# A change to a kernel

A Trainium2 kernel in Tile. Each change is traced through the code before it is run; then its result is given, and at the end why.

## The inputs

From the reference program:

~~~python
D_MODEL = 1024
BATCH = 1
SEQ = 1024
DEPTH = 1
PLE_DIM = 256
RMS_EPS = 1e-6
RET_HEADS = 8
RET_HEAD_DIM = 64
RET_WIDTH = RET_HEADS * RET_HEAD_DIM
RET_CHUNK = 128
RET_GN_EPS = 1e-5
ROPE_BASE = 10000.0
RWKV_HEADS = 8
RWKV_HEAD_DIM = 64
RWKV_WIDTH = RWKV_HEADS * RWKV_HEAD_DIM
DECAY_LORA = 64
AAA_LORA = 64
GATE_LORA = 128
RWKV_GN_EPS = 64e-5
L2_EPS = 1e-12
PEER_HEADS = 8
PEER_N_KEYS = 128
PEER_N_EXPERTS = PEER_N_KEYS * PEER_N_KEYS
PEER_QUERY_DIM = 256
PEER_HALF = PEER_QUERY_DIM // 2
PEER_TOPK = 16
PEER_TOKEN_BLOCK = 128
RET_SIZES = (RET_WIDTH, RET_WIDTH, RET_WIDTH, RET_WIDTH)
RWKV_SIZES = (RWKV_WIDTH, RWKV_WIDTH, RWKV_WIDTH, DECAY_LORA, AAA_LORA, GATE_LORA)
GATE_SIZES = (D_MODEL, D_MODEL)
RET_COLS = sum(RET_SIZES)
RWKV_COLS = sum(RWKV_SIZES)
GATE_COLS = sum(GATE_SIZES)
IN_COLS = RET_COLS + RWKV_COLS + GATE_COLS
kernel_name = 'hybrid_retention_rwkv7_peer_block'
~~~

The reference program's inputs, by name, type and shape:

~~~text
x: float32 [1, 1024, 1024]
p: float32 [1, 1, 1024, 256]
g_mix: float32 [1, 1024]
w_in: float32 [1, 1024, 5888]
ret_gn_g: float32 [1, 512]
rwkv_mu: float32 [1, 1792]
rwkv_w0: float32 [1, 512]
rwkv_w_up: float32 [1, 64, 512]
rwkv_a0: float32 [1, 512]
rwkv_a_up: float32 [1, 64, 512]
rwkv_g_up: float32 [1, 128, 512]
rwkv_k_k: float32 [1, 512]
rwkv_k_a: float32 [1, 512]
rwkv_r_k: float32 [1, 8, 64]
rwkv_gn_g: float32 [1, 512]
rwkv_gn_b: float32 [1, 512]
w_ret_br: float32 [1, 512, 1024]
w_rwkv_br: float32 [1, 512, 1024]
w_o: float32 [1, 1024, 1024]
g_ffn: float32 [1, 1024]
w_pq: float32 [1, 1024, 2048]
peer_sub_keys: float32 [1, 8, 2, 128, 128]
peer_u: float32 [1, 16384, 1024]
peer_v: float32 [1, 16384, 1024]
g_ple: float32 [1, 1024]
w_ple_gate: float32 [1, 1024, 1024]
w_ple_up: float32 [1, 256, 1024]
g_final: float32 [1024]
~~~

## The kernel

This version passes the check below. Parts that the changes do not touch are left out, as marked.

~~~python
import math
from contextlib import ExitStack
import numpy as np
import concourse.bass as bass
import concourse.tile as tile
from concourse import mybir
F32 = mybir.dt.float32
F16 = mybir.dt.float16
F32R = mybir.dt.float32r
BF16 = mybir.dt.bfloat16
I32 = mybir.dt.int32
U32 = mybir.dt.uint32
AF = mybir.ActivationFunctionType
ALU = mybir.AluOpType
AX = mybir.AxisListType
PSUM = bass.MemoryType.PSUM
P = 128
D = 1024
S = 1024
T = 256
NB = T // 128
NC = T // 64
NP = S // T
KAPPA = math.exp(-0.5)
LOWEST = -3.0e38
RET0, RWKV0, GATE0 = 0, 2048, 3840
def _blockdiag(b):
    z = np.zeros((128, 128), np.float32)
    z[:64, :64] = b
    z[64:, 64:] = b
    return z
def make_consts():
    parts, off = [], {}
    def add(name, a):
        off[name] = (sum(p.shape[1] for p in parts), a.shape[1])
        parts.append(np.ascontiguousarray(a, np.float32))
    i = np.arange(128)
    t = np.arange(64)
    one = np.ones((64, 64), np.float32)
    add("ident", np.eye(128))
    add("iota", np.tile(np.arange(128)[None], (128, 1)))
    persistent = sum(p.shape[1] for p in parts)
    gam = 1.0 - 2.0 ** (-5.0 - np.arange(8))
    add("rdec", np.repeat(gam ** 128, 64).reshape(4, 128).T)
    add("i2", np.vstack([np.eye(64)] * 2))
    add("bones", _blockdiag(one))
    add("hsel", np.repeat(np.eye(2), 64, 0))
    add("cent", _blockdiag(np.eye(64) - 1.0 / 64))
    add("scanm", np.tile((np.arange(256) % 64 != 0)[None], (128, 1)))
    def lvl(l):
        return ((t[:, None] // (2 * l) == t[None, :] // (2 * l))
                & (t[:, None] % (2 * l) >= l) & (t[None, :] % (2 * l) < l)).astype(np.float32)
    masks = sum(p.shape[1] for p in parts)
    add("causT", i[:, None] <= i[None, :])
    lt = (t[None, :] < t[:, None])
    add("mAM", np.vstack([np.hstack([one, lt])] * 2))
    le = (t[:, None] <= t[None, :])
    add("mBN", np.vstack([np.hstack([one, le])] * 2))
    add("mBase", np.vstack([np.hstack([one, one]), np.hstack([one, le])]))
    for l in (1, 2, 4, 8, 16, 32):
        add(f"lvl{l}", _blockdiag(lvl(l)))
# ... lines 62 to 69 left out
    rot = cs.transpose(0, 1, 3, 2, 4).reshape(S, 4 * 256).astype(f4)
    return np.concatenate(parts, 1), off, (persistent, masks), rot
VEC = [("g_mix", 8), ("g_ffn", 8), ("g_ple", 8), ("rwkv_mu", 14), ("rwkv_w0", 4), ("rwkv_a0", 4),
       ("rwkv_k_k", 4), ("rwkv_k_a", 4), ("rwkv_r_k", 4), ("rwkv_gn_g", 4), ("rwkv_gn_b", 4)]
VOFF = {}
# ... lines 75 to 78 left out
NVEC = _o
def bcast_rows(ap, n):
    return bass.AP(tensor=ap.tensor, offset=ap.offset, ap=[[0, P], [1, n]])
class Builder:
    def __init__(self, ctx, tc, ins, out, off, npers, dbg=None):
        self.ctx, self.tc, self.nc = ctx, tc, tc.nc
        self.i, self.out, self.off, (self.npers, self.nmask) = ins, out, off, npers
        self.dbg = dbg or {}
        self.uid = 0
        self.ph = "s"
    def nm(self, s):
        self.uid += 1
        return f"{self.ph}.{s}_{self.uid}"
    def dump(self, key, ap, dst_slice=None):
        if key in self.dbg:
            d = self.dbg[key]
            self.nc.sync.dma_start(d if dst_slice is None else dst_slice(d), ap)
    def setup(self):
        nc, tc = self.nc, self.tc
        self.q = nc.scalar if self.cfg["mq"] else nc.sync
        self.cp = self.ctx.enter_context(tc.tile_pool(name="cp", bufs=1))
        cp = self.cp
        self.cpers = cp.tile([P, self.npers], F32, name="cpers")
        self.q.dma_start(self.cpers, self.i["c_misc"][:, :self.npers])
        self.ident = self.cpers[:, 0:128]
        self.iota = self.cpers[:, 128:256]
        self.iota16 = cp.tile([P, 16], F16, name="iota16")
        nc.vector.tensor_copy(self.iota16, self.iota[:, 0:16])
        self.iota8 = cp.tile([P, 128, 8], BF16, name="iota8")
        nc.vector.tensor_copy(self.iota8, self.iota[:, :, None].to_broadcast([P, 128, 8]))
        self.vt = cp.tile([P, NVEC], F32, name="vt")
        self.rw_state = cp.tile([64, 4, 128], F32, name="rw_state")
        self.ret_state = cp.tile([P, 4, 128], F32, name="ret_state")
        nc.vector.memset(self.rw_state, 0.0)
        nc.vector.memset(self.ret_state, 0.0)
        self.omu = cp.tile([P, 14], F32, name="omu")
        self.zlast = cp.tile([P, 14], F32, name="zlast")
        nc.vector.memset(self.zlast, 0.0)
        self.oka = cp.tile([P, 4], F32, name="oka")
        self.x1d = tc.dram_tile([S, D], F32, name="x1d")
        self.h2d = tc.dram_tile([S, D], F32, name="h2d")
        self.idsd = tc.dram_tile([S, 128], I32, name="idsd")
        self.gated = tc.dram_tile([S, 128], F32, name="gated")
        self.wd = tc.dram_tile([S, 128], F32, name="wd")
        self.x2d = tc.dram_tile([S, D], F32, name="x2d")
# ... lines 124 to 128 left out
        self.skd = tc.dram_tile([P, 16, 128], F32, name="skd")
        self.ijd = tc.dram_tile([P, 2, S], F32, name="ijd")
    def v(self, name, k=0):
        c = VOFF[name] + k
        return self.vt[:, c:c + 1]
    def const(self, name):
        o, n = self.off[name]
        if o >= self.nmask:
            return self.cmask[:, o - self.nmask:o - self.nmask + n]
        return self.cmix[:, o - self.npers:o - self.npers + n]
    def open_mixers(self):
        nc, tc = self.nc, self.tc
        mctx = self.mctx = ExitStack()
        def pool(name, bufs, **kw):
            return mctx.enter_context(tc.tile_pool(name=name, bufs=bufs, **kw))
        self.mc = pool("mc", 1)
        self.wk = pool("wk", 2)
        self.ps = pool("psmm", 4, space=PSUM)
        self.pt = self.pf
        self.pb = (2, 2, 2)
        self.stm = 0
        ncols = self.i["c_misc"].shape[1]
        self.cmix = self.mc.tile([P, self.nmask - self.npers], F32, name="cmix")
        self.q.dma_start(self.cmix, self.i["c_misc"][:, self.npers:self.nmask])
        self.cmask = self.mc.tile([P, ncols - self.nmask], BF16, name="cmask")
# ... lines 154 to 172 left out
        for k in range(2):
            RB1 = mc.tile([P, NC, 256], F32, name=f"RB1_{k}")
            RB2 = mc.tile([P, NC, 256], F32, name=f"RB2_{k}")
            for t in (RB1, RB2):
                nc.gpsimd.memset(t[:, :, 0:128], 0.0)
                nc.vector.tensor_copy(t[:, :, 128:192], i2[:, None, :].to_broadcast([P, NC, 64]))
            self.opsets.append((RB1, RB2))
        skr = self.i["peer_sub_keys"][0].rearrange("h c k d -> k (h c) d")
        for q in range(4):
# ... lines 182 to 187 left out
            st = self.st([P, 4, 128], "M")
            nc.scalar.copy(st.rearrange("p a b -> p (a b)"), pt)
            self.q.dma_start(self.skd[:, q * 4:q * 4 + 4, :], st)
    def flat(self, name):
        ap = self.i[name]
        n = 1
        for s_ in ap.shape:
            n *= s_
        return bass.AP(tensor=ap.tensor, offset=ap.offset, ap=[[1, n]])
    def mm(self):
        return self.ps.tile([P, 512], F32, tag="mm", name=self.nm("mm"), bufs=self.pb[0])
    def pr(self):
        return self.ps.tile([P, 512], F32, tag=f"pr{self.stm}", name=self.nm("pr"), bufs=self.pb[1])
    def st(self, shape, tag, dtype=F32):
        return self.wk.tile(shape, dtype, tag=f"{tag}{self.stm}", name=self.nm(tag), bufs=1)
    def pf(self):
        return self.ps.tile([P, 512], F32, tag="pf", name=self.nm("pf"), bufs=self.pb[2])
    def weights(self, src):
        nc, wp = self.nc, self.wp
        kc, n = src.shape[0] // P, src.shape[1]
        size, braw, bhi = self.wcfg
        step = min(kc, size // n)
        out = []
        for k0 in range(0, kc, step):
            raw = wp.tile([P, size], F32, tag="raw", name=self.nm("raw"), bufs=braw)
            hi = wp.tile([P, size], F32R, tag="whi", name=self.nm("whi"), bufs=bhi)
            lo = wp.tile([P, size], F32R, tag="wlo", name=self.nm("wlo"), bufs=bhi)
            rv, hv, lv = (t[:, :step * n].rearrange("p (k n) -> p k n", k=step) for t in (raw, hi, lo))
            nc.sync.dma_start(rv, src[k0 * P:(k0 + step) * P, :].rearrange("(k p) n -> p k n", p=P))
            with self.tc.high_priority():
                nc.scalar.copy(hv, rv)
                nc.vector.tensor_sub(lv, rv, hv)
            out += [(hv[:, k], lv[:, k]) for k in range(step)]
        return out
    def plain(self, src):
        kc, n = src.shape[0] // P, src.shape[1]
        size, bufs = self.wcfg[:2]
        step = min(kc, size // n)
        out = []
        for k0 in range(0, kc, step):
            raw = self.wp.tile([P, size], F32, tag="raw", name=self.nm("raw"), bufs=bufs)
            rv = raw[:, :step * n].rearrange("p (k n) -> p k n", k=step)
            self.nc.sync.dma_start(rv, src[k0 * P:(k0 + step) * P, :].rearrange("(k p) n -> p k n", p=P))
            out += [rv[:, k] for k in range(step)]
        return out
    def mm4(self, out, terms):
        for j, (l, r) in enumerate(terms):
            self.nc.tensor.matmul(out, l, r, start=(j == 0), stop=(j == len(terms) - 1))
    def mm3(self, out, terms):
        n = len(terms)
        for j, (lh, ll, rh, rl) in enumerate(terms):
            self.nc.tensor.matmul(out, lh, rh, start=(j == 0), stop=False)
            self.nc.tensor.matmul(out, lh, rl, start=False, stop=False)
            self.nc.tensor.matmul(out, ll, rh, start=False, stop=(j == n - 1))
    def rstd(self, x, eps=1e-6, n=D):
        nc, pool = self.nc, self.npool
        junk = pool.tile([P, D], BF16, tag="stage", name=self.nm("junk"), bufs=3 if pool is self.h1 else 1)
        st = pool.tile([P, 2], F32, tag="st", name=self.nm("st"), bufs=4)
        nc.scalar.activation(junk, x, AF.Square, accum_out=st[:, 0:1])
        nc.vector.tensor_scalar(st[:, 0:1], st[:, 0:1], 1.0 / n, eps, op0=ALU.mult, op1=ALU.add)
        self.rsqrt(st[:, 1:2], st[:, 0:1], pool=pool)
        return st[:, 1:2]
    def rsqrt(self, y, x, wide=None, pool=None):
        V = self.nc.vector
        n = x.shape[-1]
        t = pool.tile([P, n], F32, tag=f"rsq{n}", name=self.nm("rsq"), bufs=2) if pool else self.st([P, n], f"rsq{n}")
        V.tensor_scalar(y.bitcast(I32), x.bitcast(I32), -0.5, 1597463007.0, op0=ALU.mult, op1=ALU.add)
        for step in range(3):
            V.tensor_mul(t, x, y)
            V.scalar_tensor_tensor(t, t, -0.5, y, op0=ALU.mult, op1=ALU.mult)
            if wide is None or step < 2:
                V.scalar_tensor_tensor(y, t, 1.5, y, op0=ALU.add, op1=ALU.mult)
            else:
                sh = list(wide.shape)
                V.scalar_tensor_tensor(wide, t[:, :, None].to_broadcast(sh), 1.5, y[:, :, None].to_broadcast(sh),
                                       op0=ALU.add, op1=ALU.mult)
    def to_T(self, xs, gname, hi, lo):
        nc = self.nc
        for kc in range(8):
            pt = self.mm()[:, :T]
            for tb in range(NB):
                nc.tensor.transpose(pt[:, tb * 128:(tb + 1) * 128], xs[tb][:, kc * 128:(kc + 1) * 128], self.ident)
            g = self.v(gname, kc)
            nc.scalar.activation(hi[:, kc, :], pt, AF.Copy, scale=g)
            nc.vector.scalar_tensor_tensor(lo[:, kc, :], pt, g, hi[:, kc, :], op0=ALU.mult, op1=ALU.subtract)
    def project(self, t0, n):
        self.ph = f"P{t0}"
        nc, h1 = self.nc, self.h1
        self.t0, self.n = t0, n
        self.chunk = n if n <= 512 else n // 2
        hT = [h1.tile([P, 8, n], F32R, tag=f"hT{k}", name=self.nm("hT")) for k in range(2)]
        self.rgn = h1.tile([P, 512], F32, tag="rgn", name=self.nm("rgn"))
        self.q.dma_start(self.rgn, bcast_rows(self.flat("ret_gn_g"), 512))
        self.lora = h1.tile([P, 512], F32, tag="lora", name=self.nm("lora"))
        self.q.dma_start(self.lora[0:64], self.i["rwkv_w_up"][0])
        self.q.dma_start(self.lora[64:128], self.i["rwkv_a_up"][0])
        self.gup = h1.tile([P, 512], F32, tag="gup", name=self.nm("gup"))
        self.q.dma_start(self.gup, self.i["rwkv_g_up"][0])
        for b2 in range(n // T):
            xs = []
            for tb in range(NB):
                self.stm = tb
                x = self.st([P, D], "FQ")
                r0 = t0 + b2 * T + tb * 128
                self.q.dma_start(x, self.i["x"][0, r0:r0 + 128, :])
                r = self.rstd(x)
# ... lines 294 to 297 left out
    def columns(self, w):
        for c0 in range(0, self.n, self.chunk):
            tt = slice(c0, c0 + self.chunk)
            pz = self.mm()[:, :self.chunk]
            self.mm3(pz, [(*w[kc], self.hT[0][:, kc, tt], self.hT[1][:, kc, tt]) for kc in range(8)])
            yield slice(self.t0 + c0, self.t0 + c0 + self.chunk), pz
    def stage(self, bufs=3):
        return self.h1.tile([P, 512], F32, tag="stage", name=self.nm("stage"), bufs=bufs)
    def project_rwkv(self):
        self.ph = f"Pw{self.t0}"
# ... lines 308 to 340 left out
    def project_gates(self, cts):
        self.ph = f"Pg{self.t0}"
        nc = self.nc
        w_in = self.i["w_in"][0]
        for ct in cts:
            w = self.weights(w_in[:, GATE0 + ct * 128:GATE0 + ct * 128 + 128])
            for tt, pz in self.columns(w):
                o = self.stage()[:, :self.chunk]
                nc.scalar.activation(o, pz, AF.Sigmoid)
                self.q.dma_start(self.gd[ct % 8, :, ct // 8, tt], o)
    def project_ret(self, cts):
        self.ph = f"Pr{self.t0}"
        nc, wk, hT = self.nc, self.wk, self.hT
        w_in = self.i["w_in"][0]
        for ct in cts:
            w = self.weights(w_in[:, ct * 256:ct * 256 + 256])
            cs = slice(ct * 256, ct * 256 + 256)
            for tb in range(self.n // 128):
# ... lines 359 to 363 left out
                if ct < 4:
                    rt = self.h1.tile([P, 2, 128], F32, tag="rot", name=self.nm("rot"), bufs=2)
# ... lines 366 to 382 left out
    def retention(self, hf):
        self.ph = f"T{hf}"
        nc = self.nc
        R = self.ret_state
        for tb in range(NB):
# ... lines 388 to 453 left out
    def rwkv(self, hf):
        for p in range(4):
            self.rwkv_pair(hf, p)
    def rwkv_pair(self, hf, p):
        self.ph = f"R{hf}{p}"
# ... lines 459 to 461 left out
        V = nc.vector
        tt = slice(hf * T, hf * T + T)
        def wT(tag):
            return self.st([P, T], tag)
        def c3(ap):
            return ap.rearrange("p (c t) -> p c t", c=NC)
        def load(j, tag):
            t = wT(tag)
            self.q.dma_start(t, self.zsd[j, p, :, tt])
            return t
        zr, zk, zv, cs, a = (load(j, t) for j, t in enumerate(("zr", "zkk", "zvv", "cs", "aa")))
        V.tensor_tensor_scan(cs, self.const("scanm"), cs, 0.0, op0=ALU.mult, op1=ALU.add)
        E = self.st([P, NC, 65], "E")
# ... lines 475 to 490 left out
        k2 = wT("t1")
# ... lines 492 to 500 left out
        ST = self.st([P, NC + 1, 2, 64], "ST")
# ... lines 502 to 510 left out
        PC = self.st([64, 2, NC], "PC")
        nc.scalar.copy(PC.rearrange("p h c -> p (h c)"), pc[0:64, :2 * NC])
        FQ = self.rwkv_group(self.opsets[p % 2])
# ... lines 514 to 526 left out
        Y = wT("t1")
        nc.scalar.copy(Y, pY)
        self.dump("orwkv", Y, lambda d: d[p * 128:p * 128 + 128, tt])
        po = self.pr()[:, :T]
        nc.tensor.matmul(po, self.const("cent"), Y, start=True, stop=True)
        oc = wT("t2")
        nc.scalar.copy(oc, po)
        sq = wT("t1")
        nc.scalar.activation(sq, po, AF.Square)
# ... lines 536 to 538 left out
        V.tensor_mul(oc, oc, load(5, "zkk"))
        self.dump("yrwkv", oc, lambda d: d[p * 128:p * 128 + 128, tt])
        self.q.dma_start(self.yd[:, 4 + p, tt], oc)
    def head_rsqrt(self, sq, op, guard, scale=1.0):
        nc = self.nc
        pn = self.pr()
        for tb in range(NB):
# ... lines 546 to 552 left out
        for tb in range(NB):
# ... lines 554 to 557 left out
    def rwkv_group(self, ops):
        nc = self.nc
        RB1, RB2 = ops
        V = nc.vector
        def g4(tag):
            return self.st([P, NC, 128], tag)
        def bc(m, n):
            return m[:, None, :].to_broadcast([P, n, 128])
        def j4(t):
            return t.rearrange("p (j n) -> p j n", j=NC)
        M, LT, AM, BN = g4("M"), g4("LT"), g4("AM"), g4("BN")
        for half in range(2):
            p1, p2 = self.pr(), self.pr()
            sl = slice(half * 2, half * 2 + 2)
            for j in range(2):
                c = half * 2 + j
                nc.tensor.matmul(p1[:, j * 256:j * 256 + 256], RB2[:, c, 0:128], RB1[:, c, :], start=True, stop=True)
                nc.tensor.matmul(p2[:, j * 256:j * 256 + 256], RB1[:, c, 0:128], RB2[:, c, :], start=True, stop=True)
# ... lines 576 to 579 left out
            V.tensor_mul(BN[:, sl], q2[:, :, 128:256], bc(self.const("mBN"), 2))
            nc.scalar.copy(LT[:, sl], q2[:, :, 0:128])
        V.tensor_add(M, M, bc(self.ident, NC))
        for l in (2, 4, 8, 16, 32):
            X = g4("X")
# ... lines 585 to 587 left out
            MT = g4("MT")
            pt = self.pr()
            for j in range(NC):
                nc.tensor.transpose(pt[:, j * 128:j * 128 + 128], M[:, j], self.ident)
            nc.scalar.copy(MT.rearrange("p j n -> p (j n)"), pt)
            V.tensor_mul(X, j4(px), bc(self.const(f"lvl{l}"), NC))
            pm = self.pr()
# ... lines 595 to 600 left out
        Z = BN
        nc.scalar.copy(Z.rearrange("p j n -> p (j n)"), pz)
        FQ = self.st([P, 2, NC, 128], "FQ")
        r = [slice(0, 64), slice(64, 128)]
        for h in range(2):
            pb = self.pr()
# ... lines 607 to 612 left out
    def branches(self, u):
        self.ph = f"M{u}"
        nc, big = self.nc, self.big
        t0, n = self.cfg["mf"][u]
        yT = big.tile([P, 8, n], F32, tag="yT", name=self.nm("yT"))
        self.q.dma_start(yT, self.yd[:, :, t0:t0 + n])
        mT = big.tile([P, 8, n], F32, tag="mT", name=self.nm("mT"))
        wr, ww = self.i["w_ret_br"][0], self.i["w_rwkv_br"][0]
        for dt in range(8):
            dc = slice(dt * 128, dt * 128 + 128)
            sg = big.tile([P, 2, n], F32, tag="sg", name=self.nm("sg"), bufs=2)
            self.q.dma_start(sg, self.gd[dt, :, :, t0:t0 + n])
            w = self.plain(wr[:, dc]) + self.plain(ww[:, dc])
            for b in range(2):
# ... lines 627 to 631 left out
    def w_out(self, u, mT):
        self.ph = f"O{u}"
        nc, big = self.nc, self.big
        t0, n = self.cfg["mf"][u]
        wo = self.i["w_o"][0]
        xs = []
        for tb in range(n // 128):
            x = big.tile([P, D], F32, tag=f"x1_{tb}", name=self.nm("x1"))
            self.q.dma_start(x, self.i["x"][0, t0 + tb * 128:t0 + tb * 128 + 128, :])
            xs.append(x)
        for ct in range(4):
            cs = slice(ct * 256, ct * 256 + 256)
            w = self.plain(wo[:, cs])
            for tb in range(n // 128):
                tt = slice(tb * 128, tb * 128 + 128)
                po = self.mm()[:, :256]
                self.mm4(po, [(mT[:, kc, tt], w[kc]) for kc in range(8)])
                nc.vector.tensor_add(xs[tb][:, cs], xs[tb][:, cs], po)
        for tb in range(n // 128):
            self.dump("x1", xs[tb], lambda d: d[t0 + tb * 128:t0 + tb * 128 + 128, :])
        return xs
    def norm2(self, u, xs):
        self.ph = f"N{u}"
        nc, big = self.nc, self.big
        V = nc.vector
        t0, n = self.cfg["mf"][u]
        hT = big.tile([P, 8, n], F32, tag="h2T" if n <= T else "yT", name=self.nm("h2T"))
        for tb in range(n // 128):
            rows = slice(t0 + tb * 128, t0 + tb * 128 + 128)
            self.q.dma_start(self.x1d[rows, :], xs[tb])
            r = self.rstd(xs[tb])
            h2 = big.tile([P, D], F32, tag="row", name=self.nm("h2"))
# ... lines 664 to 673 left out
    def queries(self, u, hT):
        self.ph = f"F{u}"
        nc, big = self.nc, self.big
        t0, n = self.cfg["mf"][u]
        w_pq = self.i["w_pq"][0]
        for h in range(8):
            sk = big.tile([P, 2, 128], F32, tag="sk", name=self.nm("sk"), bufs=2)
            self.q.dma_start(sk, self.skd[:, 2 * h:2 * h + 2, :])
            qs = []
            for c in range(2):
# ... lines 684 to 687 left out
                qT = big.tile([P, n], F32, tag="qT", name=self.nm("qT"), bufs=3 if n <= T else 2)
                nc.scalar.copy(qT, pq)
                qs.append(qT)
            for b in range(0, n // 128, 2):
# ... lines 692 to 696 left out
                sc = big.tile([P, 2, 2, 128], F32, tag="sc", name=self.nm("sc"), bufs=2)
                nc.scalar.copy(sc, pS)
                b0 = t0 // 128 + b
                self.q.dma_start(self.scd[b0:b0 + 2, :, h].rearrange("b p c n -> p b c n"), sc)
    def choose(self, b):
        self.ph = f"S{b}"
        tv = self.sel.tile([P, 8, 2, 16], F32, tag="tv", name=self.nm("tv"), bufs=1)
        ti = self.sel.tile([P, 8, 2, 16], U32, tag="ti", name=self.nm("ti"), bufs=1)
        for h in range(0, 8, 2):
            sc = self.sel.tile([P, 2, 2, 128], F32, tag="oh", name=self.nm("sc"), bufs=2)
            self.q.dma_start(sc, self.scd[b, :, h:h + 2])
            for k in range(2):
                for c in range(2):
                    self.top16(tv[:, h + k, c, :], ti[:, h + k, c, :], sc[:, k, c, :])
        self.select(b, tv, ti)
    def top16(self, v, i, s):
        V = self.nc.vector
        V.max(v[:, 0:8], s)
        V.max_index(i[:, 0:8], v[:, 0:8], s)
        V.match_replace(s, v[:, 0:8], s, LOWEST)
        V.max(v[:, 8:16], s)
        V.max_index(i[:, 8:16], v[:, 8:16], s)
    BOXES = [(0, 1, 16), (1, 3, 8), (4, 4, 4), (8, 8, 1)]
    cfg = dict(nv=5, parts=((0, 256), (256, 768)), mq=0, vq=1, wp1=(512, 4, 4), mf=((0, 256), (256, 256), (512, 512)), wp2=(1024, 4, 0), nu=3,
               order="[0 w R0 r T0 g ] { M0 O0 N0 F0 } [1 w S0 S1 R1 r T1 R2 D0 g T2 D1 ] "
                     "{ M1 O1 N1 F1 | R3 T3 M2 S2 O2 N2 S3 F2 }",
               later=("D2 S4 D3 S5", "D4 D5 S6 S7", "G6 G7", ""), dense=3)
    def select(self, b, tv, ti):
        self.ph = f"S{b}"
        nc, wk = self.nc, self.sel
        V = nc.vector
        def t(tag, dt, shape=(8, 16)):
            return wk.tile([P, *shape], dt, tag=tag, name=self.nm(tag), bufs=2 if tag == "oh" else 1)
        cand = t("oh", F32, (8, 64))
        o = 0
        for i0, ni, nj in self.BOXES:
            sh = [P, 8, ni, nj]
            V.tensor_add(cand[:, :, o:o + ni * nj].rearrange("p h (i j) -> p h i j", i=ni),
                         tv[:, :, 0, i0:i0 + ni, None].to_broadcast(sh), tv[:, :, 1, None, 0:nj].to_broadcast(sh))
            o += ni * nj
        tih = t("tih", F16, (8, 2, 16))
        V.tensor_copy(tih, ti)
# ... lines 739 to 743 left out
        V.tensor_scalar(m, bp, 3, None, op0=ALU.logical_shift_right)
        V.tensor_scalar(n, bp, 2, None, op0=ALU.logical_shift_right)
# ... lines 746 to 752 left out
        V.scalar_tensor_tensor(m, n, 15.0, m, op0=ALU.add, op1=ALU.add)
        V.tensor_tensor(m, bp, m, op=ALU.bitwise_and)
        V.tensor_copy(rank[:, 1], m)
        ijf = t("ijf", F32, (2, 8, 16))
        sh = [P, 4, 16, 16]
        i16 = self.iota16[:, None, None, :].to_broadcast(sh)
        for c in range(2):
            for hh in (slice(0, 4), slice(4, 8)):
                oh = t("oh", F32, (8, 64)).rearrange("p a b -> p (a b)").bitcast(F16)
                oh = oh.rearrange("p (h k n) -> p h k n", h=4, k=16)
                V.tensor_tensor(oh, rank[:, c, hh, :, None].to_broadcast(sh), i16, op=ALU.is_equal)
                V.tensor_mul(oh, oh, tih[:, hh, c, None, :].to_broadcast(sh))
                for w in (8, 4, 2):
                    V.tensor_add(oh[:, :, :, 0:w], oh[:, :, :, 0:w], oh[:, :, :, w:2 * w])
                V.tensor_add(ijf[:, c, hh, :], oh[:, :, :, 0], oh[:, :, :, 1])
        ijf = ijf.rearrange("p c h k -> p c (h k)")
        gt, s8 = t("gt", F32), t("s8", F32, (2, 8))
        V.tensor_sub(gt, bv, bv[:, :, 0:1].to_broadcast([P, 8, 16]))
        nc.scalar.activation(gt, gt, AF.Exp)
        V.tensor_reduce(s8[:, 0], gt, axis=AX.X, op=ALU.add)
        V.reciprocal(s8[:, 1], s8[:, 0])
        V.tensor_mul(gt, gt, s8[:, 1, :, None].to_broadcast([P, 8, 16]))
        ids = t("ids", I32, (128,))
        V.scalar_tensor_tensor(ids, ijf[:, 0], 128.0, ijf[:, 1], op0=ALU.mult, op1=ALU.add)
        pt = self.pt()[:, :256]
        for j in range(2):
            nc.tensor.transpose(pt[:, j * 128:j * 128 + 128], ijf[:, j, :], self.ident)
        ijT = t("ijT", F32, (2, 128))
        nc.scalar.copy(ijT.rearrange("p a b -> p (a b)"), pt)
        rows = slice(b * 128, b * 128 + 128)
        self.q.dma_start(self.idsd[rows, :], ids)
        self.q.dma_start(self.gated[rows, :], gt.rearrange("p h k -> p (h k)"))
        self.q.dma_start(self.ijd[:, :, rows], ijT)
        self.dump("ids", ids, lambda d: d[rows, :])
        self.dump("gates", gt.rearrange("p h k -> p (h k)"), lambda d: d[rows, :])
    def open_dots(self, n):
        up = ExitStack()
        self.up = up.enter_context(self.tc.tile_pool(name=self.nm("up"), bufs=1, side="right"))
        self.nu = n
        return up
    def dots(self, b, direct=False):
        self.ph = f"D{b}"
        nc, up = self.nc, self.up
        V = nc.vector
        rows = slice(b * 128, b * 128 + 128)
        def t128(tag, dt=F32, bufs=1):
            return up.tile([P, 128], dt, tag=tag, name=self.nm(tag), bufs=bufs)
        ids, gt = t128("u_ids", I32), t128("u_gt")
        self.q.dma_start(ids, self.idsd[rows, :])
        self.q.dma_start(gt, self.gated[rows, :])
        h2 = up.tile([P, D], F32, tag="u_h2", name=self.nm("u_h2"), bufs=1)
        self.q.dma_start(h2, self.h2d[rows, :])
        act = t128("u_act")
        table = self.i["peer_u"][0]
        for k in range(128):
            u = up.tile([P, D], F32, tag="u", name=self.nm("u"), bufs=self.nu)
            nc.gpsimd.indirect_dma_start(out=u, out_offset=None, in_=table,
                                         in_offset=bass.IndirectOffsetOnAxis(ap=ids[:, k:k + 1], axis=0))
            V.scalar_tensor_tensor(u, u, 1.0, h2, op0=ALU.mult, op1=ALU.mult, accum_out=act[:, k:k + 1])
        self.dump("act", act, lambda d: d[rows, :])
        t = t128("u_t", bufs=1)
        nc.scalar.activation(t, act, AF.Square)
        V.tensor_scalar(t, t, 0.044715, 1.0, op0=ALU.mult, op1=ALU.add)
        V.tensor_mul(t, t, act)
        nc.scalar.activation(t, t, AF.Tanh, scale=math.sqrt(2.0 / math.pi))
        V.scalar_tensor_tensor(t, t, 1.0, act, op0=ALU.add, op1=ALU.mult)
        V.scalar_tensor_tensor(t, t, 0.5, gt, op0=ALU.mult, op1=ALU.mult)
        self.dump("w", t, lambda d: d[rows, :])
        if not direct:
            self.q.dma_start(self.wd[rows, :], t)
            return
        self.ph = f"G{b}"
        table = self.i["peer_v"][0]
        x = up.tile([P, D], F32, tag="u_h2", name=self.nm("u_x"), bufs=1)
        self.q.dma_start(x, self.x1d[rows, :])
        for k in range(128):
            u = up.tile([P, D], F32, tag="u", name=self.nm("v"), bufs=self.nu)
            nc.gpsimd.indirect_dma_start(out=u, out_offset=None, in_=table,
                                         in_offset=bass.IndirectOffsetOnAxis(ap=ids[:, k:k + 1], axis=0))
            V.scalar_tensor_tensor(x, u, t[:, k:k + 1], x, op0=ALU.mult, op1=ALU.add)
        self.q.dma_start(self.x2d[rows, :], x)
        self.dump("x2", x, lambda d: d[rows, :])
    def open_values(self):
        vc = ExitStack()
        e = vc.enter_context
        self.wl = e(self.tc.tile_pool(name="wl", bufs=1))
        self.vp = e(self.tc.tile_pool(name="vp", bufs=2))
        self.pacc = e(self.tc.tile_pool(name="pacc", bufs=4, space=PSUM))
        self.pw = e(self.tc.tile_pool(name="pw", bufs=3, space=PSUM))
        self.pt = lambda: self.pw.tile([P, 512], F32, tag="pw", name=self.nm("pt"))
        return vc
    def keys(self, q):
        self.ph = f"W{q}"
        nc, vp = self.nc, self.vp
        V = nc.vector
        t0 = q * 256
        ijf = vp.tile([P, 2, 256], F32, tag="x", name=self.nm("ijf"), bufs=1)
        self.q.dma_start(ijf, self.ijd[:, :, t0:t0 + 256])
        ij = vp.tile([P, 2, 256], BF16, tag="ij", name=self.nm("ij"))
        V.tensor_copy(ij, ijf)
        w3 = vp.tile([P, 3, 256], BF16, tag="w3", name=self.nm("w3"))
        pt = self.pw.tile([P, 512], F32, tag="pw", name=self.nm("pwT"))
        for tb in range(2):
            w = vp.tile([P, 128], F32, tag="w", name=self.nm("w"))
            self.q.dma_start(w, self.wd[t0 + tb * 128:t0 + tb * 128 + 128, :])
            nc.tensor.transpose(pt[:, tb * 128:tb * 128 + 128], w, self.ident)
        rest = vp.tile([P, 256], F32, tag="rest", name=self.nm("rest"), bufs=1)
        nc.scalar.copy(rest, pt[:, :256])
        for k in range(3):
            V.tensor_copy(w3[:, k], rest)
            if k < 2:
                V.tensor_sub(rest, rest, w3[:, k])
        return ij, w3
    def build(self, q, half, kw):
        self.ph = f"W{q}"
        nc, vp = self.nc, self.vp
        V = nc.vector
        ij, w3 = kw
        W = self.wl.tile([P, 64, 256], F32, tag=f"W{half}", name=self.nm("W"))
        for t8 in range(0, 256, 8):
            A = vp.tile([P, 128, 8], BF16, tag="A", name=self.nm("A"))
            B = vp.tile([P, 3, 64, 8], BF16, tag="B", name=self.nm("B"))
            one = vp.tile([P, 64, 8], BF16, tag="one", name=self.nm("one"), bufs=1)
            pw = self.pw.tile([P, 512], F32, tag="pw", name=self.nm("pw"))
            tt = slice(t8, t8 + 8)
            V.tensor_tensor(A, self.iota8, ij[:, None, 0, tt].to_broadcast([P, 128, 8]), op=ALU.is_equal)
            V.tensor_tensor(one, self.iota8[:, half * 64:half * 64 + 64],
                            ij[:, None, 1, tt].to_broadcast([P, 64, 8]), op=ALU.is_equal)
            for k in range(3):
                V.tensor_mul(B[:, k], one, w3[:, None, k, tt].to_broadcast([P, 64, 8]))
            for t in range(8):
                for k in range(3):
                    nc.tensor.matmul(pw[:, t * 64:t * 64 + 64], A[:, :, t], B[:, k, :, t], start=(k == 0), stop=(k == 2))
            nc.scalar.copy(W[:, :, tt].rearrange("p j t -> p t j"), pw.rearrange("p (t j) -> p t j", t=8))
        return W
    def stream(self, q, half, W, acc):
        self.ph = f"V{q}"
        nc, vp = self.nc, self.vp
        table = self.i["peer_v"][0].rearrange("(a b) d -> a b d", b=128)
        for jj in range(64):
            j = half * 64 + jj
            v = vp.tile([P, D], F32, tag="v", name=self.nm("v"), bufs=self.cfg["nv"])
            nc.sync.dma_start(v, table[:, j, :])
            for tb in range(2):
                for n in range(2):
                    nc.tensor.matmul(acc[tb][n], W[:, jj, tb * 128:tb * 128 + 128], v[:, n * 512:n * 512 + 512],
                                     start=(j == 0), stop=(j == 127))
    def values(self):
        V, nc, vp = self.nc.vector, self.nc, self.vp
        self.q = nc.scalar if self.cfg["vq"] else nc.sync
        kw = self.keys(0)
        W = [self.build(0, h, kw) for h in range(2)]
        nq = self.cfg["dense"]
        for q in range(nq):
            for step in self.cfg["later"][q].split():
                if step[0] == "S":
                    self.choose(int(step[1:]))
                else:
                    self.dots(int(step[1:]), step[0] == "G")
            acc = [[self.pacc.tile([P, 512], F32, tag="acc", name=self.nm("acc")) for _ in range(2)] for _ in range(2)]
            self.stream(q, 0, W[0], acc)
            if q < nq - 1:
                kw = self.keys(q + 1)
                W[0] = self.build(q + 1, 0, kw)
            self.stream(q, 1, W[1], acc)
            if q < nq - 1:
                W[1] = self.build(q + 1, 1, kw)
            self.ph = f"V{q}"
            for tb in range(2):
                rows = slice(q * 256 + tb * 128, q * 256 + tb * 128 + 128)
                for n in range(2):
                    cols = slice(n * 512, n * 512 + 512)
                    x = vp.tile([P, 512], F32, tag="x", name=self.nm("x"), bufs=1)
                    self.q.dma_start(x, self.x1d[rows, cols])
                    V.tensor_add(x, x, acc[tb][n])
                    self.q.dma_start(self.x2d[rows, cols], x)
                    self.dump("x2", x, lambda d: d[rows, cols])
    def open_tail(self):
        c = ExitStack()
        e = c.enter_context
        self.open_weights(c, "wp3", 1024, 3, 3)
        self.big = e(self.tc.tile_pool(name="tbig", bufs=2))
        self.npool = self.wk = e(self.tc.tile_pool(name="twk", bufs=2))
        self.ps = e(self.tc.tile_pool(name="tps", bufs=4, space=PSUM))
        self.pb = (8, 0, 0)
        self.gfin = self.wk.tile([P, D], F32, tag="gfin", name="gfin", bufs=1)
        self.q.dma_start(self.gfin, bcast_rows(self.flat("g_final"), D))
        return c
    def tail(self, hf):
        self.ph = f"L{hf}"
        nc, big, wk = self.nc, self.big, self.wk
        V = nc.vector
        t0 = hf * T
        wg, wu = self.i["w_ple_gate"][0], self.i["w_ple_up"][0]
        hT = [big.tile([P, 8, T], F32R, tag=f"hT{k}", name=self.nm("h3T")) for k in range(2)]
        pT = [big.tile([P, 2, T], F32R, tag=f"pT{k}", name=self.nm("pT")) for k in range(2)]
        x2s, xn, pps = [], [], []
        for tb in range(NB):
            rows = slice(t0 + tb * 128, t0 + tb * 128 + 128)
            x = wk.tile([P, D], F32, tag="x2", name=self.nm("x2"), bufs=4)
            self.q.dma_start(x, self.x2d[rows, :])
            r = self.rstd(x)
            n = wk.tile([P, D], F32, tag="xn", name=self.nm("xn"), bufs=4)
            V.tensor_scalar(n, x, r, None, op0=ALU.mult)
            pp = wk.tile([P, 256], F32, tag="pp", name=self.nm("pp"), bufs=4)
# ... lines 958 to 962 left out
        for kc in range(2):
            pt = self.mm()[:, :T]
            for tb in range(NB):
                nc.tensor.transpose(pt[:, tb * 128:tb * 128 + 128], pps[tb][:, kc * 128:kc * 128 + 128], self.ident)
            nc.scalar.copy(pT[0][:, kc, :], pt)
            V.tensor_sub(pT[1][:, kc, :], pt, pT[0][:, kc, :])
        for ct in range(4):
            cs = slice(ct * 256, ct * 256 + 256)
            w, wq = self.weights(wg[:, cs]), self.weights(wu[:, cs])
            for tb in range(NB):
                tt = slice(tb * 128, tb * 128 + 128)
                po = self.mm()[:, :256]
                self.mm3(po, [(hT[0][:, kc, tt], hT[1][:, kc, tt], *w[kc]) for kc in range(8)])
                pu = self.mm()[:, :256]
                self.mm3(pu, [(pT[0][:, kc, tt], pT[1][:, kc, tt], *wq[kc]) for kc in range(2)])
                sg = wk.tile([P, 256], F32, tag="sg", name=self.nm("sg"))
                nc.scalar.activation(sg, po, AF.Sigmoid)
                V.tensor_mul(sg, sg, pu)
                V.tensor_add(x2s[tb][:, cs], x2s[tb][:, cs], sg)
        for tb in range(NB):
            rows = slice(t0 + tb * 128, t0 + tb * 128 + 128)
            r = self.rstd(x2s[tb])
            o = wk.tile([P, D], F32, tag="o", name=self.nm("o"))
            V.scalar_tensor_tensor(o, x2s[tb], r, self.gfin, op0=ALU.mult, op1=ALU.mult)
            self.q.dma_start(self.out[0, rows, :], o)
    def open_weights(self, ctx, name, size, raw, hi, side="left"):
        self.wcfg = (size, raw, hi)
        self.wp = ctx.enter_context(self.tc.tile_pool(name=name, bufs=2, side=side))
    def open_part(self):
        h1 = ExitStack()
        self.npool = self.h1 = h1.enter_context(self.tc.tile_pool(name=self.nm("h1"), bufs=1, side="right"))
        self.open_weights(h1, self.nm("wp1"), *self.cfg["wp1"], "right")
        return h1
    def open_big(self):
        bg = ExitStack()
        self.npool = self.big = bg.enter_context(self.tc.tile_pool(name=self.nm("big"), bufs=1, side="right"))
        return bg
    def mixers(self):
        up = self.open_dots(self.cfg["nu"])
        self.sel = up.enter_context(self.tc.tile_pool(name="sel", bufs=1, side="right"))
        self.open_mixers()
        mT, xs, h2T = {}, {}, {}
        for step in self.cfg["order"].split():
            op, k = step[0], int(step[1:] or 0)
            if op == "[":
                pools = self.open_part()
                self.project(*self.cfg["parts"][k])
            elif op in "{|":
                if op == "{":
                    outer = ExitStack()
                    self.open_weights(outer, self.nm("wp2"), *self.cfg["wp2"], "right")
                else:
                    pools.close()
                pools = self.open_big()
# ... lines 1017 to 1038 left out
            elif op == "S":
                self.choose(k)
            else:
                self.dots(k)
        self.mctx.close()
        return up
    def run(self):
        self.setup()
        up = self.mixers()
        vc = self.open_values()
        self.values()
        vc.close()
        tl = self.open_tail()
        for hf in range(NP):
            self.tail(hf)
        tl.close()
        up.close()
_INS = ["x", "p", "g_mix", "w_in", "ret_gn_g", "rwkv_mu", "rwkv_w0", "rwkv_w_up", "rwkv_a0", "rwkv_a_up", "rwkv_g_up",
        "rwkv_k_k", "rwkv_k_a", "rwkv_r_k", "rwkv_gn_g", "rwkv_gn_b", "w_ret_br", "w_rwkv_br", "w_o", "g_ffn", "w_pq",
        "peer_sub_keys", "peer_u", "peer_v", "g_ple", "w_ple_gate", "w_ple_up", "g_final"]
def kernel(**inputs):
# ... lines 1060 to 1066 left out
    for name, a in given.items():
        arrays[f"in_{name}_dram"] = a
        ins[name] = nc.dram_tensor(f"in_{name}_dram", a.shape, mybir.dt.from_np(a.dtype), kind="ExternalInput").ap()
    out = nc.dram_tensor("out_0_dram", (1, S, D), F32, kind="ExternalOutput").ap()
# ... lines 1071 to 1076 left out
~~~

## The check

Each version is built for the chip and then run in the instruction-level simulator with its race detector on. The run must end, and the outputs must be finite and agree with the reference within bounds. A version can fail by a data race, a semaphore race, a deadlock, NaN or inf, wrong values, a read of memory that it has not written, or a refusal by the build. The simulator fills memory that was never written with NaN and refuses most reads of bytes that still belong to an earlier tile. Tile gives a tile its slot at its first write; tiles of one tag take their slots in the order in which the code first writes them, while other ready work may be reordered; a deadlock over slots is found when the kernel is built.

## Change 1, to the kernel above

~~~diff
--- before.py
+++ after.py
@@ -717,10 +717,11 @@
         V.max(v[:, 8:16], s)
         V.max_index(i[:, 8:16], v[:, 8:16], s)
     BOXES = [(0, 1, 16), (1, 3, 8), (4, 4, 4), (8, 8, 1)]
-    cfg = dict(nv=5, parts=((0, 256), (256, 768)), mq=0, vq=1, wp1=(512, 4, 4), mf=((0, 256), (256, 256), (512, 512)), wp2=(1024, 4, 0), nu=3,
+    cfg = dict(nv=5, parts=((0, 256), (256, 768)), mq=0, vq=1, wp1=(512, 4, 4), mf=((0, 256), (256, 256), (512, 256), (768, 256)), wp2=(1024, 4, 0), nu=3,
+               units=((0, 384), (384, 384), (768, 256)), ju=((0, 32), (32, 32), (64, 32), (96, 32)),
                order="[0 w R0 r T0 g ] { M0 O0 N0 F0 } [1 w S0 S1 R1 r T1 R2 D0 g T2 D1 ] "
-                     "{ M1 O1 N1 F1 | R3 T3 M2 S2 O2 N2 S3 F2 }",
-               later=("D2 S4 D3 S5", "D4 D5 S6 S7", "G6 G7", ""), dense=3)
+                     "{ M1 O1 N1 F1 R3 T3 M2 O2 N2 S2 F2 M3 O3 N3 S3 F3 } D2",
+               later=("D3 S4 S5", "D4 D5 S6 S7", "D6 D7"))
     def select(self, b, tv, ti):
         self.ph = f"S{b}"
         nc, wk = self.nc, self.sel
@@ -835,91 +836,101 @@
     def open_values(self):
         vc = ExitStack()
         e = vc.enter_context
-        self.wl = e(self.tc.tile_pool(name="wl", bufs=1))
+        self.wl = e(self.tc.tile_pool(name="wl", bufs=2))
         self.vp = e(self.tc.tile_pool(name="vp", bufs=2))
-        self.pacc = e(self.tc.tile_pool(name="pacc", bufs=4, space=PSUM))
-        self.pw = e(self.tc.tile_pool(name="pw", bufs=3, space=PSUM))
+        self.pacc = e(self.tc.tile_pool(name="pacc", bufs=6, space=PSUM))
+        self.pw = e(self.tc.tile_pool(name="pw", bufs=2, space=PSUM))
         self.pt = lambda: self.pw.tile([P, 512], F32, tag="pw", name=self.nm("pt"))
         return vc
-    def keys(self, q):
-        self.ph = f"W{q}"
+    def keys(self, u):
+        self.ph = f"W{u}"
         nc, vp = self.nc, self.vp
         V = nc.vector
-        t0 = q * 256
-        ijf = vp.tile([P, 2, 256], F32, tag="x", name=self.nm("ijf"), bufs=1)
-        self.q.dma_start(ijf, self.ijd[:, :, t0:t0 + 256])
-        ij = vp.tile([P, 2, 256], BF16, tag="ij", name=self.nm("ij"))
+        t0, n = self.cfg["units"][u]
+        ijf = vp.tile([P, 2, n], F32, tag="x", name=self.nm("ijf"), bufs=1)
+        self.q.dma_start(ijf, self.ijd[:, :, t0:t0 + n])
+        ij = vp.tile([P, 2, n], BF16, tag="ij", name=self.nm("ij"))
         V.tensor_copy(ij, ijf)
-        w3 = vp.tile([P, 3, 256], BF16, tag="w3", name=self.nm("w3"))
+        w3 = vp.tile([P, 3, n], BF16, tag="w3", name=self.nm("w3"))
         pt = self.pw.tile([P, 512], F32, tag="pw", name=self.nm("pwT"))
-        for tb in range(2):
+        for tb in range(n // 128):
             w = vp.tile([P, 128], F32, tag="w", name=self.nm("w"))
             self.q.dma_start(w, self.wd[t0 + tb * 128:t0 + tb * 128 + 128, :])
             nc.tensor.transpose(pt[:, tb * 128:tb * 128 + 128], w, self.ident)
-        rest = vp.tile([P, 256], F32, tag="rest", name=self.nm("rest"), bufs=1)
-        nc.scalar.copy(rest, pt[:, :256])
+        rest = vp.tile([P, n], F32, tag="rest", name=self.nm("rest"), bufs=1)
+        nc.scalar.copy(rest, pt[:, :n])
         for k in range(3):
             V.tensor_copy(w3[:, k], rest)
             if k < 2:
                 V.tensor_sub(rest, rest, w3[:, k])
         return ij, w3
-    def build(self, q, half, kw):
-        self.ph = f"W{q}"
+    def build(self, u, k, kw):
+        self.ph = f"W{u}"
         nc, vp = self.nc, self.vp
         V = nc.vector
         ij, w3 = kw
-        W = self.wl.tile([P, 64, 256], F32, tag=f"W{half}", name=self.nm("W"))
-        for t8 in range(0, 256, 8):
+        n = self.cfg["units"][u][1]
+        j0, nj = self.cfg["ju"][k]
+        W = self.wl.tile([P, nj, n], F32, tag="W", name=self.nm("W"))
+        for t8 in range(0, n, 8):
             A = vp.tile([P, 128, 8], BF16, tag="A", name=self.nm("A"))
-            B = vp.tile([P, 3, 64, 8], BF16, tag="B", name=self.nm("B"))
-            one = vp.tile([P, 64, 8], BF16, tag="one", name=self.nm("one"), bufs=1)
+            B = vp.tile([P, 3, nj, 8], BF16, tag="B", name=self.nm("B"))
+            one = vp.tile([P, nj, 8], BF16, tag="one", name=self.nm("one"), bufs=1)
             pw = self.pw.tile([P, 512], F32, tag="pw", name=self.nm("pw"))
             tt = slice(t8, t8 + 8)
             V.tensor_tensor(A, self.iota8, ij[:, None, 0, tt].to_broadcast([P, 128, 8]), op=ALU.is_equal)
-            V.tensor_tensor(one, self.iota8[:, half * 64:half * 64 + 64],
-                            ij[:, None, 1, tt].to_broadcast([P, 64, 8]), op=ALU.is_equal)
+            V.tensor_tensor(one, self.iota8[:, j0:j0 + nj],
+                            ij[:, None, 1, tt].to_broadcast([P, nj, 8]), op=ALU.is_equal)
             for k in range(3):
-                V.tensor_mul(B[:, k], one, w3[:, None, k, tt].to_broadcast([P, 64, 8]))
+                V.tensor_mul(B[:, k], one, w3[:, None, k, tt].to_broadcast([P, nj, 8]))
             for t in range(8):
                 for k in range(3):
-                    nc.tensor.matmul(pw[:, t * 64:t * 64 + 64], A[:, :, t], B[:, k, :, t], start=(k == 0), stop=(k == 2))
-            nc.scalar.copy(W[:, :, tt].rearrange("p j t -> p t j"), pw.rearrange("p (t j) -> p t j", t=8))
+                    nc.tensor.matmul(pw[:, t * nj:t * nj + nj], A[:, :, t], B[:, k, :, t], start=(k == 0), stop=(k == 2))
+            nc.scalar.copy(W[:, :, tt].rearrange("p j t -> p t j"), pw[:, :8 * nj].rearrange("p (t j) -> p t j", t=8))
         return W
-    def stream(self, q, half, W, acc):
-        self.ph = f"V{q}"
+    def stream(self, u, k, W, acc):
+        self.ph = f"V{u}"
         nc, vp = self.nc, self.vp
         table = self.i["peer_v"][0].rearrange("(a b) d -> a b d", b=128)
-        for jj in range(64):
-            j = half * 64 + jj
+        j0, nj = self.cfg["ju"][k]
+        for jj in range(nj):
+            j = j0 + jj
             v = vp.tile([P, D], F32, tag="v", name=self.nm("v"), bufs=self.cfg["nv"])
             nc.sync.dma_start(v, table[:, j, :])
-            for tb in range(2):
-                for n in range(2):
-                    nc.tensor.matmul(acc[tb][n], W[:, jj, tb * 128:tb * 128 + 128], v[:, n * 512:n * 512 + 512],
+            for tb in range(len(acc)):
+                for h in range(2):
+                    nc.tensor.matmul(acc[tb][h], W[:, jj, tb * 128:tb * 128 + 128], v[:, h * 512:h * 512 + 512],
                                      start=(j == 0), stop=(j == 127))
+    def later(self, steps):
+        for step in steps.split():
+            if step[0] == "S":
+                self.choose(int(step[1:]))
+            else:
+                self.dots(int(step[1:]), step[0] == "G")
     def values(self):
         V, nc, vp = self.nc.vector, self.nc, self.vp
         self.q = nc.scalar if self.cfg["vq"] else nc.sync
-        kw = self.keys(0)
-        W = [self.build(0, h, kw) for h in range(2)]
-        nq = self.cfg["dense"]
-        for q in range(nq):
-            for step in self.cfg["later"][q].split():
-                if step[0] == "S":
-                    self.choose(int(step[1:]))
-                else:
-                    self.dots(int(step[1:]), step[0] == "G")
-            acc = [[self.pacc.tile([P, 512], F32, tag="acc", name=self.nm("acc")) for _ in range(2)] for _ in range(2)]
-            self.stream(q, 0, W[0], acc)
-            if q < nq - 1:
-                kw = self.keys(q + 1)
-                W[0] = self.build(q + 1, 0, kw)
-            self.stream(q, 1, W[1], acc)
-            if q < nq - 1:
-                W[1] = self.build(q + 1, 1, kw)
-            self.ph = f"V{q}"
-            for tb in range(2):
-                rows = slice(q * 256 + tb * 128, q * 256 + tb * 128 + 128)
+        units, nk = self.cfg["units"], len(self.cfg["ju"])
+        work = [(u, k) for u in range(len(units)) for k in range(nk)]
+        kw, W = {0: self.keys(0)}, {}
+        for i in range(2):
+            W[i] = self.build(*work[i], kw[0])
+        for i, (u, k) in enumerate(work):
+            if k == 0:
+                self.later(self.cfg["later"][u])
+                acc = [[self.pacc.tile([P, 512], F32, tag="acc", name=self.nm("acc")) for _ in range(2)]
+                       for _ in range(units[u][1] // 128)]
+            self.stream(u, k, W.pop(i), acc)
+            if i + 2 < len(work):
+                u2, k2 = work[i + 2]
+                if u2 not in kw:
+                    kw[u2] = self.keys(u2)
+                W[i + 2] = self.build(u2, k2, kw[u2])
+            if k < nk - 1:
+                continue
+            self.ph = f"V{u}"
+            for tb in range(units[u][1] // 128):
+                rows = slice(units[u][0] + tb * 128, units[u][0] + tb * 128 + 128)
                 for n in range(2):
                     cols = slice(n * 512, n * 512 + 512)
                     x = vp.tile([P, 512], F32, tag="x", name=self.nm("x"), bufs=1)
~~~

### Trace

1. The diff, hunk by hunk.
   - `cfg`: `mf` goes from three units to four of 256 tokens. `units` (384, 384, 256 tokens) and `ju` (four groups of 32 keys) are new. `order` and `later` are rewritten, and `dense` is dropped.
   - `open_values`: `wl` gets bufs=2, `pacc` 6 banks, `pw` 2 banks.
   - `keys`: widths become `n`. It touches tags x, ij, w3, w, rest and DRAM `ijd`, `wd`.
   - `build`: one tag "W" of shape [P, nj, n]. The `pw` columns are `8 * nj`.
   - `stream`: `acc` has `len(acc)` token blocks and the key range comes from `ju`.
   - `later` helper and `values`: the work is a flat list of (u, k) with a lookahead of two.

2. PSUM banks. Is 6 + 2 too many? The pools total 8 banks of 2 KiB, and a partition has 8. Each [P, 512] F32 tile is one bank. `self.mctx.close()` ends the mixers' PSUM pool before `open_values`. The total fits exactly.

3. PSUM slots. Unit 0 allocates 3 x 2 = 6 acc tiles. Unit 1's six are first written in `stream(1, 0)` at i=4, after unit 0 is evacuated at i=3 (`k < nk - 1` is false). Unit 2 needs 4. With `pw` at 2 banks, `keys`, `build` and `select` each use a tile and read it out before taking many more. No cycle appears.

4. Shapes in `build`. With nj=32, `pw[:, t * nj:t * nj + nj]` reaches column 256 at t=7, and `pw[:, :8 * nj]` reads exactly those. The widths 384 and 256 are both multiples of 8. `pt[:, :n]` with n=384 is covered by three transposes of 128 columns. `self.iota8[:, j0:j0 + nj]` ends at 96 + 32 = 128. All are in bounds.

5. SBUF. W was 2 x 64 KiB; it is now 2 x 32 x 384 x 4 = 2 x 48 KiB = 96 KiB. Tag x grows from 2 to 3 KiB, and rest, ij and w3 grow by about half. B shrinks from 2 x 3 KiB to 2 x 1.5 KiB. The net effect is a decrease.

6. W slots. `W[0]` and `W[1]` fill both buffers. `W[i + 2]` is first written after `stream(u, k, W.pop(i), acc)` is coded, so the old reader is traced earlier. At i=0 that is W[2] = (0,2), at i=5 it is W[7] = (1,3), and at i=9 it is W[11] = (2,3). This closes.

7. Accumulation. `start=(j == 0)` fires in group k=0 and `stop=(j == 127)` in group 3 (96 + 31). Each acc tile owns its bank, and the matmuls of `build` go to `pw` banks, so `start` clears nothing else. The Trainium skill's PSUM page describes the clear as covering the whole bank but only that bank.

8. The order string. M2 (tokens 512 to 767) comes after R2, T2. M3 comes after R3, T3. S2 and S3 read `scd` blocks 2 and 3, written by F1. S4 and S5 need F2, and S6 and S7 need F3, all in the mixers. D2 comes after S2. How `mixers` handles `}` without a preceding `|` is left out, and no claim rests on it. With all units at 256, `norm2` takes tag "h2T", and `queries` runs `range(0, 2, 2)` once per head.

9. DRAM `wd` is where `dots` leaves its weights, through `self.q.dma_start(self.wd[rows, :], t)`, and `keys` is its reader. Who writes each block before its read?
   - `keys(0)` reads tokens 0 to 383, which are blocks 0, 1, 2. D0, D1 and D2 are all in `order`. This read is good.
   - `ijd` for the same blocks comes from S0, S1, S2. Also good.

10. When does `keys(1)` run? `work` is (0,0), (0,1), (0,2), (0,3), (1,0), ... By hand:
    - i=0: `self.later(self.cfg["later"][0])` runs "D3 S4 S5"; stream (0,0); build work[2] = (0,2), whose keys are already in `kw`.
    - i=1: stream (0,1); build (0,3).
    - i=2: stream (0,2); `u2, k2 = work[4]` = (1,0). Unit 1 is not in `kw`, so `kw[u2] = self.keys(u2)` runs here.
    - i=3: stream (0,3); build (1,1); evacuate unit 0.
    - i=4: k is 0, so later[1] = "D4 D5 S6 S7" runs only now.

11. What does `keys(1)` need? `units[1]` is (384, 384), so tokens 384 to 767, blocks 3, 4, 5. The `wd` reads are rows 384..511, 512..639 and 640..767. Block 3 was written by D3 in later[0]. Blocks 4 and 5 are written only by D4 and D5, in later[1], traced two trips later. `ijd` is fine there, because S4 and S5 ran in later[0].

12. Could another writer have filled `wd` rows 512..767? The printed `wd` lines are the allocation in `setup`, the store in `dots` and the load in `keys`. The printed part of `setup` puts nothing in it, and `order` holds only D0, D1, D2. Could the scheduler move D4 ahead? Dependencies follow the code's order: the load is traced first, so D4's store becomes a write after a read and has to wait for it. Reordering cannot supply the data.

13. Comparison with the old plan: `keys(q + 1)` ran after later[q], and later[0] held D2 and D3, exactly unit 1's blocks. There later[0] and later[1] each fed the next unit. The new lists do not: later[0] lacks D4 and D5. The same holds for unit 2. `keys(2)` runs at i=6 (work[8] = (2,0)) and reads blocks 6 and 7, while "D6 D7" is in later[2], at i=8.

14. Consequence. The DMA `self.wd[t0 + tb * 128:...]` for unit 1 with tb=1 reads DRAM rows 512..639 that nothing has written. The simulator holds NaN there. The bytes then go to the transpose, `rest`, `w3`, B, W and all of unit 1's acc, so the output rows could not be finite either. The first thing wrong is the read itself. It is ordered against the later store, so it is not a race, and no wait is left without its increment.

15. Remaining places, briefly. Tag x with one buffer alternates between `ijf` (read by one copy) and the evacuation tiles, in code order. Blocks 6 and 7 of `x2d` now come from unit 2's evacuation, so dropping "G6 G7" leaves no gap. The printed code has no other use of `dense`.

16. Weighing. One fault is certain on every schedule: `keys(1)` loads `wd` blocks 4 and 5 ahead of D4 and D5, and `keys(2)` repeats it for blocks 6 and 7. It comes before any wrong value could be compared. The forecast is a failure by reading memory never written; the nearest alternative is that it gets reported through the NaN it carries.

Verdict before the run: it reads memory that it has not written, or goes out of bounds (chance of passing: 3 in 100).

### Result

The version produced NaN or inf.

~~~text
NonfiniteError: wd_79 has 16384 nan elements, 100%
~~~

## Trying a fix

Steps 11 and 13 found this: the 16384 NaN elements of wd_79 match one 128 x 128 block of wd, wholly unwritten. D4 and D5 must move to later[0], and D6 and D7 to later[1], each after its own S step; the lookahead stays.

~~~diff
--- before.py
+++ after.py
@@ -722,5 +722,5 @@
                order="[0 w R0 r T0 g ] { M0 O0 N0 F0 } [1 w S0 S1 R1 r T1 R2 D0 g T2 D1 ] "
                      "{ M1 O1 N1 F1 R3 T3 M2 O2 N2 S2 F2 M3 O3 N3 S3 F3 } D2",
-               later=("D3 S4 S5", "D4 D5 S6 S7", "D6 D7"))
+               later=("D3 S4 S5 D4 D5", "S6 S7 D6 D7", ""))
     def select(self, b, tv, ti):
         self.ph = f"S{b}"
~~~

later[0] at i=0 now stores wd blocks 3 to 5 before keys(1) at i=2, and later[1] at i=4 stores blocks 6 and 7 before keys(2) at i=6. S4 to S7 precede their D steps. No tile, size or buffer count changes, and the empty third list yields no step. The remaining risk is a second fault that the NaN hid, perhaps in the left-out lines of the rewritten order, or in a wider tile; that seems small. Chance of passing: 88 in 100.

The patched version passed the check.

The pass confirms that the D steps of `order` (blocks 0 to 2) and of the `later` lists (blocks 3 to 7) supply every `wd` block that `keys` reads, with `units`, `ju` and the lookahead of two kept; the patched version was not run on a chip. The patch cures the fault. It gives up the placing of D4 and D5 beside unit 1's streams and of D6 and D7 beside unit 2's, since each pair now comes one unit earlier. Issuing `keys(u2)` and its builds only after `later[u2]` would be another place, at the cost of the lookahead.

## Why change 1 failed

The deciding rule comes from the code's order and the check's stated NaN fill: a load gets data only from a store that the code issues before it, and Tile's dependencies follow that order. A later store merely waits for the load.

Before the change, `keys(q + 1)` stood after `later[q]`, which held that unit's D steps.

A chip would be harmed too: the load is coded ahead of the store, so tokens 512 to 1023 would get weights from stale DRAM.

The trace in hindsight. Steps 10 and 11 decided it, and step 13 found the same slip for `keys(2)`, which the patched version mends as well. Step 16 ranked the unwritten read itself first, and the run reported it through its NaN, the alternative that step named.

Step 14 is false in "all of unit 1's acc": `w3` keeps tokens in separate columns and `acc[tb]` takes only `W[:, jj, tb * 128:tb * 128 + 128]`. So acc[1] and acc[2], tokens 512 to 767, turn NaN, while acc[0], tokens 384 to 511, stays finite.

Step 8 leaves `}` open, as `mixers` is partly left out; the patched version keeps that `order` and passes.

To carry over. When a loop that prefetches is re-cut, list for each prefetch the trip that issues it and check that every DRAM block it reads has its producer coded ahead of it: before the loop, in an earlier trip or earlier in the same one.
